# A change to a kernel

A Trainium2 kernel in raw Bass. Each change is traced through the code before it is run; then its result is given, and at the end why.

## The inputs

From the reference program:

~~~python
D_MODEL = 1024
BATCH = 1
SEQ = 256
DEPTH = 2
N_MIXERS = 4
EPS = 1e-6
Q_BLOCK = 128
CHUNK = 128
MLA_HEADS = 8
MLA_NOPE = 128
MLA_ROPE = 64
MLA_V = 128
MLA_Q_LORA = 384
MLA_KV_LORA = 256
ROPE_THETA = 10000.0
DIFF_HEADS = 8
DIFF_HD = D_MODEL // (2 * DIFF_HEADS)
MLSTM_HEADS = 8
MLSTM_QK = D_MODEL // 2 // MLSTM_HEADS
MLSTM_V = D_MODEL // MLSTM_HEADS
RET_HEADS = D_MODEL // 256
RET_QK = 256
RET_V = 2 * D_MODEL // RET_HEADS
FFN_HIDDEN = 2816
CONV_W = 3
DEPTH_2 = 1
ATT_HEADS = 8
ATT_HEAD_DIM = 128
ATT_WIDTH = ATT_HEADS * ATT_HEAD_DIM
MOBA_BLOCK = 256
MOBA_TOPK = 3
Q_CHUNK = 128
ROPE_THETA_2 = 500000.0
ROPE_DIM = ATT_HEAD_DIM // 4
GDN_HEADS = 8
GDN_KDIM = 128
GDN_VDIM = 128
GDN_KWIDTH = GDN_HEADS * GDN_KDIM
GDN_VWIDTH = GDN_HEADS * GDN_VDIM
CONV_WIDTH = 4
GDN_CHUNK = 64
NEG = -1e30
IN_COLS = int(sum(IN_SPLITS))
IN_OFFSETS = [int(o) for o in np.cumsum(IN_SPLITS)[:-1]]
_drawn_inputs = setup_inputs
def setup_inputs(seed=0):
    out = dict(first_inputs(seed))
    for name, value in second_inputs(seed + 1).items():
        if name != "x":
            out[name + "_2"] = value
    return out
def setup_inputs(seed=0):
    import zlib
    import numpy as np
    out = dict(_drawn_inputs(seed))
    spreads = {}
    factors = {'ffn_conv_b': 3.934, 'diff_subln_g': 4.383, 'gdn_norm_w_2': 3.041, 'post_norm_w_2': 2.798}
    for name, (base, spread) in spreads.items():
        noise = np.random.default_rng([zlib.crc32(name.encode()), seed]).standard_normal(out[name].shape)
        drawn = base * np.exp(spread * noise) if base else spread * noise
        out[name] = __import__('jax').numpy.asarray(drawn.astype(out[name].dtype))
    for name, factor in factors.items():
        out[name] = (out[name] * factor).astype(out[name].dtype)
    return out
~~~

## The kernel

This version passes the check below. Parts that the changes do not touch are left out, as marked.

~~~python
from contextlib import ExitStack
import math
import numpy as np
import concourse.bass as bass
from concourse import mybir
F32 = mybir.dt.float32
F32R = mybir.dt.float32r
ALU = mybir.AluOpType
ACT = mybir.ActivationFunctionType
AX = mybir.AxisListType
P = 128
TOK = 256
NT = TOK // P
D = 1024
KB = D // P
EPS = 1e-6
HEADS = 8
FFN = 2816
FFN_STEPS = FFN // (2 * P)
# ... lines 20 to 33 left out
def phases():
    every = {k: 1024 for k in range(6)}
    four = {k: 1024 for k in range(4)}
    ph = dict(
# ... lines 38 to 40 left out
        ffn0=Phase("ffn0", every, FFN_STEPS, (3,), (5,)),
        diff=Phase("diff", {k: 1024 for k in (2, 0, 1, 3)}, HEADS, (1, 3), (3,)),
        ffn1=Phase("ffn1", every, FFN_STEPS, (3,), (5,)),
        gates=Phase("gates", {4: KB * 16}, 1),
# ... lines 45 to 49 left out
    used = dict.fromkeys(range(6), 0)
    for p in ph.values():
        for k in p.widths:
            p.base[k] = used[k]
            used[k] += p.count
# ... lines 55 to 60 left out
def _vec(name, width):
    VEC[name] = (sum(w for _, w in VEC.values()), width)
for _n, _w in (("pre_gain", 5 * KB), ("q_gain", MLA_QB), ("kv_gain", MLA_KVB), ("sub_gain", 1),
               ("gdn_gain", 1), ("conv", HEADS * 12), ("ffn_conv", 2 * FFN_STEPS * 16),
# ... lines 65 to 69 left out
def _const(name, width):
    CONST[name] = (sum(w for _, w in CONST.values()), width)
# ... lines 72 to 99 left out
        both = np.concatenate([co, co], 1), np.concatenate([-si, si], 1)
# ... lines 101 to 111 left out
def lay_out(a):
# ... lines 113 to 129 left out
    put("ffn_conv", taps.reshape(2, 4, 2, FFN_STEPS, 2, P).transpose(5, 0, 3, 4, 2, 1))
# ... lines 131 to 144 left out
    down = np.concatenate([f["mla_w_dq"][0], f["mla_w_dkv"][0]], 1).reshape(KB, P, MLA_DOWN)
# ... lines 146 to 149 left out
    def heads(w, width):
        return w.reshape(-1, P, w.shape[1] // width, width).transpose(2, 1, 0, 3)
# ... lines 152 to 155 left out
    for layer in range(2):
        up = f["ffn_w_up"][layer].reshape(KB, P, 2, FFN_STEPS, 2, P)
        dn = f["ffn_w_down"][layer].reshape(FFN_STEPS, 2, P, D)
        parts = {2 * j + g: up[:, :, g, :, j].transpose(2, 1, 0, 3) for j in range(2) for g in range(2)}
        parts.update({4 + j: dn[:, j] for j in range(2)})
        chunks(f"ffn{layer}", parts)
# ... lines 162 to 171 left out
    chunks("gates", {4: w_in[:, o:o + 16].reshape(KB, P, 16).transpose(1, 0, 2)[None]})
# ... lines 173 to 177 left out
def build(nc, dram, y_out):
# ... lines 179 to 198 left out
    hn = sb("hn", [P, NT, D])
    junk = sb("junk", [P, 512])
    xh = sb("xh", [P, KB, TOK], F32R)
    xl = sb("xl", [P, KB, TOK], F32R)
# ... lines 203 to 213 left out
    W = [ctx.enter_context(nc.psum_tensor(f"work{k}", [P, 512], F32)) for k in range(4)]
    def cst(name, shape=None, **dims):
        o, w = CONST[name]
        return const[:, o:o + w] if shape is None else const[:, o:o + w].rearrange(shape, **dims)
    def vcol(name, at=0, width=None):
        o, w = VEC[name]
        if isinstance(at, int):
            return vec[:, o + at:o + at + (width or w)]
        return vec[:, bass.ds(at + o, width)]
# ... lines 223 to 226 left out
        return ap.unsqueeze(1).to_broadcast([P, n, ap.shape[1]])
    landed = [sem(f"landed{k}") for k in range(6)]
    high_done = [sem(f"high_done{k}") for k in range(6)]
    low_done = [sem(f"low_done{k}") for k in range(6)]
    used = [sem(f"used{k}") for k in range(6)]
    def load(sp, p, k, i):
        n, w = p.base[k] + i, p.widths[k]
        src = dram[f"w_{p.name}_{k}"]
        if not (isinstance(n, int) and n == 0):
            sp.wait_ge(low_done[k], n)
        at = slice(i * P, (i + 1) * P) if isinstance(i, int) else bass.ds(i * P, P)
        sp.dma_start(raw[k][:, 0:w], src[at, :]).then_inc(landed[k], 16)
    def split_high(act, p, k, i):
        n, w = p.base[k] + i, p.widths[k]
        if not (isinstance(n, int) and n == 0):
            act.wait_ge(used[k], n)
        act.wait_ge(landed[k], n * 16 + 16)
        act.activation(high[k][:, 0:w], raw[k][:, 0:w], ACT.Copy).then_inc(high_done[k], 1)
    def split_low(eng, is_gpsimd, p, k, i):
        n, w = p.base[k] + i, p.widths[k]
        if (k in p.gpsimd_low) != is_gpsimd:
            return
        eng.wait_ge(high_done[k], n + 1)
        eng.tensor_tensor(low[k][:, 0:w], raw[k][:, 0:w], high[k][:, 0:w], ALU.subtract).then_inc(low_done[k], 1)
    def refill(split, p, k, i):
        if not (isinstance(i, int) and i == p.count - 1):
            return split(p, k, i + 1)
        for q in p.after:
            if k in q.widths:
                return split(q, k, 0)
    def first_of_next(split, p):
        for q in p.after:
            for k in q.widths:
                if k not in p.widths:
                    split(q, k, 0)
    def hi_of(act):
        return lambda p, k, i: split_high(act, p, k, i)
    def lo_of(eng, is_gpsimd=False):
        return lambda p, k, i: split_low(eng, is_gpsimd, p, k, i)
    def chunk_ready(pe, p, k, i):
        pe.wait_ge(low_done[k], p.base[k] + i + 1)
    def mm3(pe, out, lhs, rhs, start, stop):
        pe.matmul(out, lhs[0], rhs[0], start=start, stop=False)
        pe.matmul(out, lhs[0], rhs[1], start=False, stop=False)
        return pe.matmul(out, lhs[1], rhs[0], start=False, stop=stop)
    def both(h, l, *at):
# ... lines 273 to 283 stand in the diff
            for half in range(2):
                c = half * 512
                last = mm3(pe, acc[:, 2 * t + half, :], (oh[:, t * P:(t + 1) * P], ol[:, t * P:(t + 1) * P]),
                           wslot(k, c, c + 512), start, stop)
        return last
    class Chain:
        def __init__(self, eng, s, per, i, seen=0):
            self.eng, self.s, self.per, self.at, self.k = eng, s, per, i * per + seen, 0
        def __call__(self, ins):
            ins.then_inc(self.s, 1)
            self.k += 1
            assert self.k <= self.per
            self.eng.wait_ge(self.s, self.at + self.k)
    def over(eng, count, body, peel_end=1):
        body(0)
        with eng.Fori(1, count - peel_end) as i:
            body(eng.snap(i))
        for i in range(count - peel_end, count):
            body(i)
    g = sems("g", "x tables const")
    n_ = sems("n", "hid sq mean root hn turned xh xl")
    h = sems("h", "qkev s mx sm e p pt ptev vev pv oh ol rope roped turned turned_ev")
    DIFF_SEEN, ATT_SEEN = HEADS, 2 * HEADS
    q_ = sems("q", "sq mean root upd gain")
    def evac_split_act(act, items, banks, base, s, turned=None):
        for p, (src, gain, h, l, bank) in enumerate(items):
            if turned:
                act.wait_ge(*turned(bank))
            if p >= banks:
                act.wait_ge(s["xl"], base + p - banks + 1)
            act.activation(h, src, ACT.Copy, scale=gain).then_inc(s["xh"], 1)
    def evac_split_dve(dve, items, base, s):
        for p, (src, gain, h, l, bank) in enumerate(items):
            dve.wait_ge(s["xh"], base + p + 1)
            dve.scalar_tensor_tensor(l, src, gain, h, ALU.mult, ALU.subtract).then_inc(s["xl"], 1)
# ... lines 319 to 336 stand in the diff
                act.wait_ge(n_["hid"], 2 * (n - 1) + t + 1)
            elif t == 0:
                act.wait_ge(g["x"], 16)
            act.activation(hn[:, t, :], hid[:, t, :], ACT.Square, accum_out=stat[:, t:t + 1]).then_inc(n_["sq"], 1)
    def pre_act_split(act, n):
        evac_split_act(act, x_items(n), 4, KB * n, n_, lambda bank: (n_["turned"], 4 * n + bank + 1))
    def pre_dve(dve, n):
# ... lines 344 to 350 stand in the diff
        evac_split_dve(dve, x_items(n), KB * n, n_)
    def pre_pool(pool, n):
        for t in range(NT):
            pool.wait_ge(n_["mean"], 2 * n + t + 1)
            pool.tensor_tensor(stat[:, 8 + t:9 + t], mean[:, t:t + 1], power[:, 0:1], ALU.pow).then_inc(n_["root"], 1)
    def post_act(act, n, p, k):
        act.wait_ge(used[k], p.base[k] + p.count)
        for t in range(NT):
            if t:
                act.wait_ge(q_["upd"], 2 * n + 1)
            act.activation(xh[:, 4 * t:4 * t + 4, :].rearrange("p b k -> p (b k)"),
                           acc[:, 2 * t:2 * t + 2, :].rearrange("p a b -> p (a b)"), ACT.Square,
                           accum_out=stat[:, 2 + t:3 + t]).then_inc(q_["sq"], 1)
    def post_dve(dve, n, p, k):
        dve.wait_ge(q_["gain"], 16 * (n + 1))
        dve.wait_ge(used[k], p.base[k] + p.count)
        for t in (1, 0):
            if t == 0:
                dve.wait_ge(q_["sq"], 2 * n + 1)
                dve.tensor_scalar(mean[:, 2:3], stat[:, 2:3], 1.0 / D, EPS, ALU.mult, ALU.add).then_inc(q_["mean"], 1)
            dve.tensor_tensor(hn[:, t, :], acc[:, 2 * t:2 * t + 2, :].rearrange("p a b -> p (a b)"), post_gain[:],
                              ALU.mult).then_inc(q_["upd"], 1)
        dve.wait_ge(q_["sq"], 2 * n + 2)
        dve.tensor_scalar(mean[:, 3:4], stat[:, 3:4], 1.0 / D, EPS, ALU.mult, ALU.add).then_inc(q_["mean"], 1)
        dve.wait_ge(q_["upd"], 2 * n + 2)
        for t in range(NT):
            dve.wait_ge(q_["root"], 2 * n + t + 1)
            dve.scalar_tensor_tensor(hid[:, t, :], hn[:, t, :], stat[:, 10 + t:11 + t], hid[:, t, :], ALU.mult,
                                     ALU.add).then_inc(n_["hid"], 1)
    def post_pool(pool, n):
        for t in range(NT):
            pool.wait_ge(q_["mean"], 2 * n + t + 1)
            pool.tensor_tensor(stat[:, 10 + t:11 + t], mean[:, 2 + t:3 + t], power[:, 0:1], ALU.pow).then_inc(q_["root"], 1)
        if n < 4:
            pool.wait_ge(q_["upd"], 2 * n + 2)
            pool.dma_start(post_gain[:], dram["post_gain"][n + 1]).then_inc(q_["gain"], 16)
    def start_sp(sp):
        sp.dma_start(hid[:], dram["x"].rearrange("(t p) d -> p t d", p=P)).then_inc(g["x"], 16)
        sp.dma_start(const[:, 0:P], dram["const"][:, 0:P]).then_inc(g["tables"], 16)
        sp.dma_start(vec[:], dram["vec"]).then_inc(g["tables"], 16)
    def start_later_sp(sp):
        sp.dma_start(const[:, P:NCONST], dram["const"][:, P:NCONST]).then_inc(g["const"], 16)
    def start_pool(pool):
        pool.dma_start(post_gain[:], dram["post_gain"][0]).then_inc(q_["gain"], 16)
    m = sems("m", "sq mean root cn turned xh xl krev rope_k qk")
    cqh, cql = sb("cqh", [P, MLA_QB, TOK], F32R), sb("cql", [P, MLA_QB, TOK], F32R)
# ... lines 397 to 405 left out
    def down_pe(pe):
        for b in range(KB):
            p, k = (ph["down_a"], b) if b < 6 else (ph["down_b"], b - 6)
            chunk_ready(pe, p, k, 0)
            if b == 0:
                pe.wait_ge(n_["xl"], KB)
            for t in range(NT):
                x = (xh[:, b, t * P:(t + 1) * P], xl[:, b, t * P:(t + 1) * P])
                mm3(pe, acc[:, t, 0:MLA_QL], x, wslot(k, 0, MLA_QL), b == 0, b == KB - 1)
                last = mm3(pe, acc[:, 2 + t, 0:320], x, wslot(k, MLA_QL, MLA_DOWN), b == 0, b == KB - 1)
            last.then_inc(used[k], 1)
        pe.wait_ge(m["cn"], 4)
        pe.wait_ge(m["rope_k"], 3)
        for src, bank, half in ((0, 0, 0), (1, 0, 1), (2, 1, 0), (3, 1, 1), (4, 2, 0), (5, 2, 1)):
            for t in range(NT):
                a = latent[:, t, src * P:(src + 1) * P] if src < 5 else rope_pad[:, t, :]
                last = pe.transpose(W[bank][:, half * TOK + t * P:half * TOK + (t + 1) * P], a, ident)
            if half:
                last.then_inc(m["turned"], 1)
    latent = sb("latent", [P, NT, 5 * P])
    def latent_items():
        def item(src, bank, half):
            h, l, gain = ((cqh, cql, vcol("q_gain", src, 1)) if src < 3 else (ckh, ckl, vcol("kv_gain", src - 3, 1)))
            b = src if src < 3 else src - 3
            return W[bank][:, half * TOK:(half + 1) * TOK], gain, h[:, b, :], l[:, b, :], bank
        return [item(0, 0, 0), item(2, 1, 0), item(4, 2, 0), item(1, 0, 1), item(3, 1, 1)]
    def down_act(act):
        split = hi_of(act)
        for k in range(2):
            refill(split, ph["down_a"], k, 0)
        act.wait_ge(used[1], 2)
        for t in range(NT):
            act.activation(hn[:, t, 0:MLA_QL], acc[:, t, 0:MLA_QL], ACT.Square, accum_out=stat[:, 4 + t:5 + t]).then_inc(m["sq"], 1)
        for t in range(NT):
            act.activation(hn[:, t, MLA_QL:MLA_QL + MLA_KVL], acc[:, 2 + t, 0:MLA_KVL], ACT.Square,
# ... lines 441 to 444 left out
        evac_split_act(act, latent_items(), 3, 0, m, lambda bank: (m["turned"], bank + 1))
        act.wait_ge(m["xl"], 3)
# ... lines 447 to 455 left out
        split = lo_of(dve)
# ... lines 457 to 480 left out
    def mla_pe(pe):
        def queries_keys(j):
            chunk_ready(pe, ph["mla"], 0, j)
            chunk_ready(pe, ph["mla"], 1, j)
            if isinstance(j, int) and j == 0:
                pe.wait_ge(m["xl"], 5)
# ... lines 487 to 489 left out
            project_t(pe, W[0][:, 0:TOK], 0, 256, 0, (cqh, cql), MLA_QB)
            project_t(pe, W[0][:, TOK:2 * TOK], 1, 256, 0, (ckh, ckl), MLA_KVB).then_inc(m["qk"], 1)
        def rotated_values(j):
            if not (isinstance(j, int) and j == 0):
                pe.wait_ge(h["vev"], j)
            project_t(pe, W[1][:, 0:TOK], 0, 256, P, (cqh, cql), MLA_QB).then_inc(used[0], 1)
            for t in range(NT):
                for b in range(MLA_KVB):
                    last = mm3(pe, W[1][:, TOK + t * P:TOK + (t + 1) * P],
                               (ckh[:, b, t * P:(t + 1) * P], ckl[:, b, t * P:(t + 1) * P]),
                               wslot(1, b * 256 + P, b * 256 + 256), b == 0, b == MLA_KVB - 1)
            last.then_inc(used[1], 1)
        def head(i):
            pe.wait_ge(h["qkev"], i + 1)
            pe.wait_ge(h["roped"], i + 1)
            first = isinstance(i, int) and i == 0
# ... lines 506 to 511 left out
            if not first:
                chunk_ready(pe, ph["mla"], 2, i - 1)
                pe.wait_ge(h["ol"], i)
                if isinstance(i, int) and i == 1:
                    rows_out(pe, 2, oh, ol, True, False).then_inc(used[2], 1)
                else:
                    rows_out(pe, 2, oh, ol, False, False).then_inc(used[2], 1)
# ... lines 519 to 541 left out
        rows_out(pe, 2, oh, ol, False, True).then_inc(used[2], 1)
    def mla_act(act):
        split = hi_of(act)
# ... lines 545 to 548 left out
        def head(i):
            first = isinstance(i, int) and i == 0
# ... lines 551 to 558 left out
            if not first:
# ... lines 560 to 571 left out
        refill(split, ph["mla"], 1, 0)
        over(act, HEADS, head, 2)
        refill(split, ph["mla"], 2, HEADS - 1)
    def mla_dve(dve):
        split = lo_of(dve)
        def rotate_queries(j):
            dve.wait_ge(used[1], ph["mla"].base[1] + j + 1)
            dve.tensor_tensor(qr_t[:], W[1][:, 0:TOK], cst("mla_rot"), ALU.mult).then_inc(h["roped"], 1)
        def take_values(j):
            if not (isinstance(j, int) and j == 0):
                dve.wait_ge(h["pv"], j)
            dve.tensor_copy(v_sb[:], W[1][:, TOK:2 * TOK].rearrange("p (t c) -> p t c", t=NT)).then_inc(h["vev"], 1)
        def head(i):
            first = isinstance(i, int) and i == 0
            more = not (isinstance(i, int) and i == HEADS - 1)
            chain = Chain(dve, h["sm"], 2, i)
            dve.wait_ge(h["s"], i + 1)
            chain(dve.tensor_reduce(soft[:, 0:2], W[2][:].rearrange("p (t k) -> p t k", t=NT), AX.X, ALU.max))
            dve.tensor_scalar(soft[:, 4:6], soft[:, 0:2], -MLA_SCALE, None, ALU.mult).then_inc(h["mx"], 1)
            for k in range(2):
                refill(split, ph["mla"], k, i)
            dve.wait_ge(h["e"], i + 1)
            chain(dve.reciprocal(soft[:, 12:14], soft[:, 8:10]))
            for t in range(NT):
                last = dve.tensor_scalar(prob[:, t, :], prob[:, t, :], soft[:, 12 + t:13 + t], None, ALU.mult)
            last.then_inc(h["p"], 1)
            if not first:
                refill(split, ph["mla"], 2, i - 1)
            if more:
                rotate_queries(i + 1)
                take_values(i + 1)
            else:
                first_of_next(split, ph["mla"])
            dve.wait_ge(h["oh"], i + 1)
            dve.tensor_tensor(ol[:], W[3][:, 0:TOK], oh[:], ALU.subtract).then_inc(h["ol"], 1)
        rotate_queries(0)
        take_values(0)
        over(dve, HEADS, head, 2)
        refill(split, ph["mla"], 2, HEADS - 1)
    f = [sems(f"f{j}", "g_mid v_mid g_tap v_tap gelu h32 hh hl") for j in range(2)]
    cg = [sb(f"cg{j}", [P, TOK]) for j in range(2)]
    cv = [sb(f"cv{j}", [P, TOK]) for j in range(2)]
    gelu = [sb(f"gelu{j}", [P, TOK]) for j in range(2)]
    h32 = [sb(f"h32_{j}", [P, TOK]) for j in range(2)]
    hh = [sb(f"hh{j}", [P, TOK], F32R) for j in range(2)]
    hl = [sb(f"hl{j}", [P, TOK], F32R) for j in range(2)]
# ... lines 618 to 630 stand in the diff
            rows_out(pe, 4 + j, hh[j], hl[j], start, stop).then_inc(used[4 + j], 1)
        def step(i):
            up(0, i)
            if not (isinstance(i, int) and i == 0):
                down(1, i - 1)
            up(1, i)
            down(0, i, start=isinstance(i, int) and i == 0)
        over(pe, FFN_STEPS, step)
        down(1, FFN_STEPS - 1, stop=True)
    def ffn_taps(layer, i, j, value, tap, lo_, hi_=None):
        at = layer * FFN_STEPS * 16 + (2 * j + value) * 4 + tap
        return vcol("ffn_conv", i * 16 + at, 1)
    def ffn_act(act, layer):
        p = (ph["ffn0"], ph["ffn1"])[layer]
# ... lines 645 to 650 stand in the diff
                if value and not (isinstance(i, int) and i + done == 0):
                    act.wait_ge(s["h32"], i + done)
# ... lines 653 to 663 stand in the diff
                act.wait_ge(used[4 + j], used_before(i, j))
            act.activation(hh[j][:], h32[j][:], ACT.Copy).then_inc(f[j]["hh"], 1)
        def used_before(i, j):
            return p.base[4 + j] + i
        def step(i):
            if isinstance(i, int) and i == FFN_STEPS - 1:
                first_of_next(split, p)
            block(0, i, lambda: None if isinstance(i, int) and i == 0 else refill(split, p, 5, i - 1))
            block(1, i, lambda: refill(split, p, 4, i))
        over(act, FFN_STEPS, step)
        refill(split, p, 5, FFN_STEPS - 1)
    def ffn_dve(dve, layer):
        p = (ph["ffn0"], ph["ffn1"])[layer]
        done = layer * FFN_STEPS
        split = lo_of(dve)
        def block(j, i):
            for value in range(2):
                bank, s = 2 * j + value, f[j]
                mid, tap, c = (s["g_mid"], s["v_mid"])[value], (s["g_tap"], s["v_tap"])[value], (cg, cv)[value][j]
                dve.wait_ge(mid, i + done + 1)
                dve.scalar_tensor_tensor(c[:, 1:TOK], W[bank][:, 0:TOK - 1], ffn_taps(layer, i, j, value, 0, 0),
                                         c[:, 1:TOK], ALU.mult, ALU.add).then_inc(tap, 1)
                dve.wait_ge(tap, 2 * (i + done) + 1)
                dve.scalar_tensor_tensor(c[:, 0:TOK - 1], W[bank][:, 1:TOK], ffn_taps(layer, i, j, value, 2, 0),
                                         c[:, 0:TOK - 1], ALU.mult, ALU.add).then_inc(tap, 1)
                refill(split, p, bank, i)
        def step(i):
            if isinstance(i, int) and i == FFN_STEPS - 1:
                first_of_next(split, p)
            block(0, i)
            if not (isinstance(i, int) and i == 0):
                refill(split, p, 5, i - 1)
            block(1, i)
            refill(split, p, 4, i)
        over(dve, FFN_STEPS, step)
        refill(split, p, 5, FFN_STEPS - 1)
    def ffn_pool(pool, layer):
        p = (ph["ffn0"], ph["ffn1"])[layer]
        done = layer * FFN_STEPS
        split = lo_of(pool, True)
        def hidden(j, i):
            s = f[j]
            pool.wait_ge(s["gelu"], i + done + 1)
            pool.wait_ge(s["v_tap"], 2 * (i + done) + 2)
            if not (isinstance(i, int) and i + done == 0):
                pool.wait_ge(s["hh"], i + done)
            pool.tensor_tensor(h32[j][:], gelu[j][:], cv[j][:], ALU.mult).then_inc(s["h32"], 1)
            pool.wait_ge(s["hh"], i + done + 1)
            pool.tensor_tensor(hl[j][:], h32[j][:], hh[j][:], ALU.subtract).then_inc(s["hl"], 1)
        def step(i):
            hidden(0, i)
            if not (isinstance(i, int) and i == 0):
                refill(split, p, 5, i - 1)
            refill(split, p, 0, i)
            refill(split, p, 1, i)
            hidden(1, i)
            refill(split, p, 2, i)
            refill(split, p, 3, i)
            refill(split, p, 4, i)
            if isinstance(i, int) and i == FFN_STEPS - 1:
                first_of_next(split, p)
        over(pool, FFN_STEPS, step)
        refill(split, p, 5, FFN_STEPS - 1)
    d = sems("d", "lam sq ms root on ot vtev vt")
    qz = [sb(f"qz{j}", [P, TOK]) for j in range(2)]
    lam = sb("lam", [P, 8])
    lam_prod = sb("lam_prod", [P, 2, 64])
    sub = sb("sub", [P, 1])
    onorm = sb("onorm", [P, NT, P])
    vt_sb = sb("vt_sb", [P, TOK])
    def diff_setup_dve(dve):
        for j in range(2):
            dve.memset(qz[j][:], 0.0)
        dve.tensor_scalar(sub[:], vcol("sub_gain"), 1.0 - LAM_INIT, None, ALU.mult)
        lp = vcol("lam").rearrange("p (a b c) -> p a b c", a=2, b=2)
        dve.tensor_tensor(lam_prod[:], lp[:, :, 0, :], lp[:, :, 1, :], ALU.mult).then_inc(d["lam"], 1)
        dve.wait_ge(d["lam"], 1)
        dve.tensor_reduce(lam[:, 0:2], lam_prod[:], AX.X, ALU.add).then_inc(d["lam"], 1)
        dve.wait_ge(d["lam"], 3)
        dve.tensor_tensor(lam[:, 4:5], lam[:, 3:4], lam[:, 2:3], ALU.subtract).then_inc(d["lam"], 1)
        dve.wait_ge(d["lam"], 4)
        dve.tensor_scalar(lam[:, 5:6], lam[:, 4:5], -LAM_INIT, None, ALU.add).then_inc(d["lam"], 1)
    def diff_setup_act(act):
# ... lines 747 to 756 stand in the diff
                pe.wait_ge(h["vev"], j + DIFF_SEEN)
            project_t(pe, W[1][:, 0:TOK], 2).then_inc(used[2], 1)
        def turn_values(j):
            pe.wait_ge(d["vtev"], j + 1)
            for t in range(NT):
                last = pe.transpose(W[1][:, t * P:(t + 1) * P], vt_sb[:, t * P:(t + 1) * P], ident)
            last.then_inc(d["vt"], 1)
        def turn_result(i):
            pe.wait_ge(d["on"], i + 1)
            for t in range(NT):
                last = pe.transpose(W[3][:, t * P:(t + 1) * P], onorm[:, t, :], ident)
            last.then_inc(d["ot"], 1)
        def add_output(i):
            chunk_ready(pe, ph["diff"], 3, i)
            pe.wait_ge(h["ol"], i + 1 + DIFF_SEEN)
            int_ = isinstance(i, int)
            rows_out(pe, 3, oh, ol, int_ and i == 0, int_ and i == HEADS - 1).then_inc(used[3], 1)
        def head(i):
            first = isinstance(i, int) and i == 0
            more = not (isinstance(i, int) and i == HEADS - 1)
            pe.wait_ge(h["qkev"], i + 1 + DIFF_SEEN)
            if not first:
                pe.wait_ge(h["ptev"], i + DIFF_SEEN)
            for j in range(2):
                for t in range(NT):
                    last = pe.matmul(W[2 + j][:, t * TOK:(t + 1) * TOK], qz[j][:, t * P:(t + 1) * P], k_sb[:],
                                     start=True, stop=True)
            last.then_inc(h["s"], 1)
            if more:
                values(i + 1)
            if not first:
                turn_result(i - 1)
            if more:
                for k in range(2):
                    queries_keys(i + 1, k)
            pe.wait_ge(h["p"], i + 1 + DIFF_SEEN)
            for t in range(NT):
                for b in range(NT):
                    last = pe.transpose(W[2][:, b * TOK + t * P:b * TOK + (t + 1) * P], prob[:, t, b * P:(b + 1) * P], ident)
            last.then_inc(h["pt"], 1)
            if not first:
                add_output(i - 1)
            if more:
                turn_values(i + 1)
                pe.wait_ge(h["qkev"], i + 2 + DIFF_SEEN)
# ... lines 802 to 819 left out
    def diff_act(act):
        split = hi_of(act)
        def take_qk(j):
            act.wait_ge(used[1], ph["diff"].base[1] + j + 1)
# ... lines 824 to 826 left out
        def take_values(j):
            act.wait_ge(used[2], ph["diff"].base[2] + j + 1)
            act.activation(vt_sb[:], W[1][:, 0:TOK], ACT.Copy).then_inc(d["vtev"], 1)
# ... lines 830 to 832 left out
        def head(i):
            first = isinstance(i, int) and i == 0
# ... lines 835 to 840 left out
            if not first:
                result_high(i - 1)
            if more:
                take_values(i + 1)
# ... lines 845 to 853 left out
            if not first:
# ... lines 855 to 864 left out
        take_values(0)
# ... lines 866 to 869 left out
    def diff_dve(dve):
        split = lo_of(dve)
        dist = cst("dist")
        def take_values(j):
            dve.wait_ge(d["vt"], j + 1)
            if not (isinstance(j, int) and j == 0):
                dve.wait_ge(h["pv"], j + DIFF_SEEN)
            dve.tensor_copy(v_sb[:], W[1][:, 0:TOK].rearrange("p (t c) -> p t c", t=NT)).then_inc(h["vev"], 1)
# ... lines 878 to 889 left out
        def head(i):
            first = isinstance(i, int) and i == 0
            more = not (isinstance(i, int) and i == HEADS - 1)
            if not first:
# ... lines 894 to 900 left out
            if not first:
# ... lines 902 to 914 left out
            if not first:
# ... lines 916 to 922 left out
            if not first:
                refill(split, ph["diff"], 3, i - 1)
            if more:
                take_values(i + 1)
# ... lines 927 to 929 left out
        take_values(0)
# ... lines 931 to 936 left out
    def diff_pool(pool):
        split = lo_of(pool, True)
# ... lines 939 to 941 left out
        def head(i):
            first = isinstance(i, int) and i == 0
            more = not (isinstance(i, int) and i == HEADS - 1)
            if not first:
# ... lines 946 to 952 left out
            if not first:
# ... lines 954 to 961 left out
    gate = {n: sb(f"gate_{n}", [P, HEADS, NT]) for n in
# ... lines 963 to 969 left out
    def gates_pe(pe):
        pe.wait_ge(n_["xl"], KB * 5)
        chunk_ready(pe, ph["gates"], 4, 0)
        for t in range(NT):
            for b in range(KB):
                last = mm3(pe, W[0][:, t * 16:(t + 1) * 16], (xh[:, b, t * P:(t + 1) * P], xl[:, b, t * P:(t + 1) * P]),
                           wslot(4, b * 16, (b + 1) * 16), b == 0, b == KB - 1)
        last.then_inc(used[4], 1)
        pe.wait_ge(z_["dve"], 5)
        pe.matmul(W[1][:, 0:16], cst("upper"), flat(gate["g"]), start=True, stop=True)
        pe.matmul(W[1][:, 16:32], cst("ones"), flat(gate["g"]), start=True, stop=True).then_inc(z_["pe"], 1)
        for c in range(2 * HEADS):
            last = pe.matmul(acc[:, c // 4, (c % 4) * P:(c % 4 + 1) * P], flat(gate["g"])[:, c:c + 1].to_broadcast([P, P]),
                             cst("upper"), start=True, stop=True)
        last.then_inc(z_["pe"], 1)
    def gates_act(act):
        act.wait_ge(z_["dve"], 1)
        act.activation(gate["th"][:], W[0][:, 0:32].rearrange("p (t x) -> p x t", t=NT)[:, 0:8, :], ACT.Tanh,
                       scale=0.5).then_inc(z_["act"], 1)
        act.wait_ge(z_["dve"], 3)
        act.activation(gate["e"][:], gate["abs"][:], ACT.Exp, scale=-1.0).then_inc(z_["act"], 1)
        act.activation(flat(gate["ea"]), vcol("a_log"), ACT.Exp).then_inc(z_["act"], 1)
        act.wait_ge(z_["act"], 2)
        act.activation(gate["ln"][:], gate["e"][:], ACT.Ln, bias=1.0).then_inc(z_["act"], 1)
        act.wait_ge(z_["dve"], 10)
        act.activation(gate["eg"][:], gate["cum"][:], ACT.Exp).then_inc(z_["act"], 1)
        act.activation(gate["kd"][:], gate["kdx"][:], ACT.Exp).then_inc(z_["act"], 1)
# ... lines 997 to 1001 left out
    def gates_dve(dve):
        dve.wait_ge(used[4], ph["gates"].base[4] + 1)
        dec = W[0][:, 0:32].rearrange("p (t x) -> p x t", t=NT)[:, 8:16, :]
        dve.tensor_tensor(gate["z"][:], dec, vcol("dt").rearrange("p (h t) -> p h t", t=NT), ALU.add).then_inc(z_["dve"], 1)
        dve.wait_ge(z_["dve"], 1)
        dve.tensor_scalar(gate["neg"][:], gate["z"][:], -1.0, None, ALU.mult).then_inc(z_["dve"], 1)
        dve.wait_ge(z_["dve"], 2)
        dve.tensor_tensor(gate["abs"][:], gate["z"][:], gate["neg"][:], ALU.max).then_inc(z_["dve"], 1)
        dve.wait_ge(z_["act"], 4)
        dve.scalar_tensor_tensor(gate["sp"][:], gate["z"][:], 0.0, gate["ln"][:], ALU.max, ALU.add).then_inc(z_["dve"], 1)
        dve.wait_ge(z_["dve"], 4)
        dve.scalar_tensor_tensor(gate["g"][:], gate["sp"][:], -1.0, gate["ea"][:], ALU.mult, ALU.mult).then_inc(z_["dve"], 1)
        dve.tensor_scalar(gate["beta"][:], gate["th"][:], 1.0, 0.5, ALU.add, ALU.mult).then_inc(z_["dve"], 1)
        dve.wait_ge(z_["dve"], 6)
        dve.tensor_scalar(gate["vbeta"][:], gate["beta"][:], 0.5, None, ALU.mult).then_inc(z_["dve"], 1)
        dve.tensor_scalar(gdn_gain[:], vcol("gdn_gain"), 0.5, None, ALU.mult).then_inc(z_["dve"], 1)
        dve.wait_ge(z_["pe"], 1)
        dve.tensor_copy(flat(gate["cum"]), W[1][:, 0:16]).then_inc(z_["dve"], 1)
        dve.wait_ge(z_["dve"], 9)
        dve.tensor_tensor(flat(gate["kdx"]), W[1][:, 16:32], flat(gate["cum"]), ALU.subtract).then_inc(z_["dve"], 1)
        dve.wait_ge(z_["act"], 5)
        dve.tensor_tensor(gate["bg"][:], gate["eg"][:], gate["beta"][:], ALU.mult).then_inc(z_["dve"], 1)
# ... lines 1024 to 1026 left out
    e_ = sems("e", "turned turned_v sums cums tv grown sq mean root tk back backev dd exp lu be kk mk mt mtev init_g bm init_v "
# ... lines 1028 to 1032 left out
    z2 = hn[:].rearrange("p t (h k) -> p (t h) k", k=TOK)
# ... lines 1034 to 1055 left out
    def quad(bank):
        return bank[:].rearrange("p (a k) -> p a k", a=4)
# ... lines 1058 to 1062 left out
    def gdn_block(pe, x, e, j, part):
# ... lines 1064 to 1069 left out
        for s in range(12 * part, 12 * part + 12):
            b, term = divmod(s, 3)
            l, r = ((high, xh), (high, xl), (low, xh))[term]
            last = pe.matmul(W[x][:, 0:TOK], l[slot][:, b * P:(b + 1) * P], r[:, b, :], start=(s == 0), stop=(s == 23))
        if part == 1:
            last.then_inc(used[slot], 1)
    def block_act(act, split, x, e, j):
        b_ = 2 * j + e
        p, slot, c = source(x, e, j)
        act.wait_ge(used[slot], p.base[slot] + c + 1)
# ... lines 1080 to 1093 left out
    def block_dve(dve, x, e, j):
        b_ = 2 * j + e
        if x < 3:
            dve.wait_ge(taps[x]["mid"], b_ + 1)
            for n, back in enumerate((1, 2, 3)):
# ... lines 1099 to 1112 left out
    def turn_pe(pe, j):
# ... lines 1114 to 1119 left out
        last.then_inc(e_["turned"], 1)
# ... lines 1121 to 1150 left out
    def squares_act(act, j, e):
        if e == 0:
            act.wait_ge(e_["turned"], j + 1)
# ... lines 1154 to 1168 left out
    def gate_at(name, j, step=1, chunk=None):
        v = flat(gate[name])
# ... lines 1171 to 1174 left out
        return v if chunk is None else v.rearrange("p (h t) -> p h t", t=NT)[:, :, chunk]
# ... lines 1176 to 1226 left out
        last = pool.tensor_tensor(dec_l[:], dec_l[:], repeat(cst("strict_lower"), 4), ALU.mult)
# ... lines 1228 to 1274 left out
    def att_start_pe(pe, part):
        for s in range(6 * part, 6 * part + 6):
            b, term = s // 3 % 8, s % 3
            if s < 48:
                t, k, o = s // 24, b // 4, b % 4 * TOK
                x, w = ((xh, high), (xh, low), (xl, high))[term]
                ops = x[:, b, t * P:(t + 1) * P], w[k][:, o:o + TOK]
                out, first, ended = W[0][:, t * TOK:(t + 1) * TOK], t == 0 and b in (0, 4), t == 1 and b in (3, 7)
            else:
                k, o = 2, b * P
                w, x = ((high, xh), (high, xl), (low, xh))[term]
                ops = w[k][:, o:o + P], x[:, b, :]
                out, first, ended = W[1][:, 0:TOK], b == 0, b == 7
            if first and term == 0:
                chunk_ready(pe, ph["att"], k, 0)
            last = pe.matmul(out, *ops, start=(b == 0 and term == 0), stop=(b == 7 and term == 2))
            if ended and term == 2:
                last.then_inc(used[k], 1)
# ... lines 1293 to 1361 left out
        split = hi_of(act)
# ... lines 1363 to 1392 left out
        split = hi_of(act)
# ... lines 1394 to 1453 left out
        split = lo_of(pool, True)
# ... lines 1455 to 1474 left out
        split = lo_of(pool, True)
# ... lines 1476 to 1498 left out
    def att_pe(pe):
        def queries_keys(j):
            if not is0(j):
                pe.wait_ge(h["qkev"], j + ATT_SEEN)
            for t in range(NT):
                for b in range(KB):
# ... lines 1505 to 1508 left out
                    last = mm3(pe, W[0][:, t * TOK:(t + 1) * TOK], (xh[:, b, t * P:(t + 1) * P], xl[:, b, t * P:(t + 1) * P]),
                               wslot(k, o, o + TOK), b == 0, b == KB - 1)
                    if t == NT - 1 and b % 4 == 3:
                        last.then_inc(used[k], 1)
        def values(j):
# ... lines 1514 to 1516 left out
            project_t(pe, W[1][:, 0:TOK], 2).then_inc(used[2], 1)
# ... lines 1518 to 1522 left out
        def turn(j):
# ... lines 1524 to 1529 left out
            last.then_inc(h["turned"], 1)
        def gates(j):
# ... lines 1532 to 1534 left out
            project_t(pe, B5[:, 0:TOK], 3).then_inc(used[3], 1)
# ... lines 1536 to 1564 left out
    def att_act(act):
        split = hi_of(act)
        def take_qk(j):
            act.wait_ge(used[1], ph["att"].base[1] + j + 1)
            act.activation(qk_row[:].rearrange("p a k -> p (a k)"), W[0][:], ACT.Copy).then_inc(h["qkev"], 1)
        def take_turned(j):
            act.wait_ge(h["turned"], j + 1)
            act.activation(qk_col[:].rearrange("p a k -> p (a k)"), B4, ACT.Copy).then_inc(h["turned_ev"], 1)
        def take_values(j):
            act.wait_ge(used[2], ph["att"].base[2] + j + 1)
            act.activation(vt_att[:], W[1][:, 0:TOK], ACT.Copy).then_inc(d["vtev"], 1)
        def gate_tanh(j):
            act.wait_ge(used[3], ph["att"].base[3] + j + 1)
# ... lines 1578 to 1580 left out
        def head(i):
# ... lines 1582 to 1595 left out
            if more:
                refill(split, ph["att"], 1, i + 1)
                take_turned(i + 1)
                take_values(i + 1)
# ... lines 1600 to 1604 left out
                gate_tanh(i + 1)
                refill(split, ph["att"], 3, i + 1)
        take_qk(0)
        refill(split, ph["att"], 0, 0)
        refill(split, ph["att"], 1, 0)
        take_values(0)
        refill(split, ph["att"], 2, 0)
        take_turned(0)
        gate_tanh(0)
        refill(split, ph["att"], 3, 0)
        over(act, HEADS, head, 2)
    def att_dve(dve):
        split = lo_of(dve)
        cos = cst("att_cos", "p (a r) -> p a r", a=4)
        sin = cst("att_sin", "p (a r) -> p a r", a=4)
        def rotate_rows(j):
            dve.wait_ge(h["qkev"], j + 1 + ATT_SEEN)
            rotate(dve, Chain(dve, h["rope"], 1, j), qk_row[:, :, 0:ROT], qk_row[:, :, 0:ROT], cos, sin, ROT // 2,
                   att_a, att_b).then_inc(h["roped"], 1)
        def take_values(j):
            dve.wait_ge(d["vt"], j + 1 + HEADS)
            if not is0(j):
                dve.wait_ge(h["pv"], j + ATT_SEEN)
            dve.tensor_copy(v_sb[:], W[1][:, 0:TOK].rearrange("p (t c) -> p t c", t=NT)).then_inc(h["vev"], 1)
        def gate_silu(j):
            dve.wait_ge(t_["zth"], j + 1)
            dve.scalar_tensor_tensor(zsilu[:], tanh_[3][:], 1.0, B5[:, 0:TOK], ALU.add, ALU.mult).then_inc(t_["zs"], 1)
        def head(i):
            more = not (isinstance(i, int) and i == HEADS - 1)
            if not more:
                first_of_next(split, ph["att"])
            chain = Chain(dve, h["sm"], 3, i, 7 * HEADS)
            dve.wait_ge(h["s"], i + 1 + ATT_SEEN)
            chain(dve.tensor_tensor(causal_prob[:], W[2][:, 0:3 * P], cst("causal"), ALU.add))
            for t in range(NT):
                a, b = KEYS[t]
                last = dve.tensor_reduce(soft[:, t:t + 1], causal_prob[:, a:b], AX.X, ALU.max)
            chain(last)
            dve.tensor_scalar(soft[:, 4:6], soft[:, 0:2], -ATT_SCALE, None, ALU.mult).then_inc(h["mx"], 1)
            dve.wait_ge(h["e"], i + 1 + ATT_SEEN)
            chain(dve.reciprocal(soft[:, 12:14], soft[:, 8:10]))
            for t in range(NT):
                a, b = KEYS[t]
                last = dve.tensor_scalar(causal_prob[:, a:b], causal_prob[:, a:b], soft[:, 12 + t:13 + t], None, ALU.mult)
            last.then_inc(h["p"], 1)
            if more:
# ... lines 1651 to 1657 stand in the diff
            if not is0(i):
                dve.wait_ge(h["oh"], i + ATT_SEEN)
                dve.wait_ge(h["ol"], i + ATT_SEEN)
# ... lines 1661 to 1666 stand in the diff
            refill(split, ph["att"], k, 0)
        take_values(0)
        refill(split, ph["att"], 2, 0)
        gate_silu(0)
        refill(split, ph["att"], 3, 0)
        over(dve, HEADS, head, 2)
    def att_pool(pool):
        split = lo_of(pool, True)
        def head(i):
            more = not (isinstance(i, int) and i == HEADS - 1)
            if more:
                for k in range(3):
                    refill(split, ph["att"], k, i + 1)
            else:
                first_of_next(split, ph["att"])
            pool.wait_ge(h["oh"], i + 1 + ATT_SEEN)
            at = slice(i, i + 1) if isinstance(i, int) else bass.ds(i, 1)
            pool.tensor_tensor(oal[:, at, :].rearrange("p a k -> p (a k)"), o32[:],
                               oah[:, at, :].rearrange("p a k -> p (a k)"), ALU.subtract).then_inc(h["ol"], 1)
            if more:
                refill(split, ph["att"], 3, i + 1)
        for k in range(4):
            refill(split, ph["att"], k, 0)
        over(pool, HEADS, head, 2)
    r_ = dict(tha=f[0]["g_mid"], thb=f[0]["v_mid"], mh=f[0]["hh"], ma=f[0]["g_tap"], mb=f[0]["v_tap"],
              sum=f[1]["g_tap"], ml=f[1]["v_tap"])
    ACT_SEEN, DVE_SEEN = 2 * FFN_STEPS, 4 * FFN_STEPS
    tha, thb = sb("tha", [P, TOK]), sb("thb", [P, TOK])
    mga, mgb = sb("mga", [P, TOK]), sb("mgb", [P, TOK])
    mg = sb("mg", [P, TOK])
    mgh, mgl = sb("mgh", [P, TOK], F32R), sb("mgl", [P, TOK], F32R)
    def out_pe(pe):
        def add_output(i, start=False, stop=False):
            chunk_ready(pe, ph["out"], 4, i)
            pe.wait_ge(r_["ml"], i + 1 + DVE_SEEN)
            rows_out(pe, 4, mgh, mgl, start, stop).then_inc(used[4], 1)
        def group(i):
            for k, x, freed in ((0, (xh, xl), (r_["tha"], ACT_SEEN)), (1, (xh, xl), (r_["thb"], ACT_SEEN)),
                                (2, (oah, oal), (r_["ma"], DVE_SEEN)), (3, (obh, obl), (r_["mb"], DVE_SEEN))):
                chunk_ready(pe, ph["out"], k, i)
                if not is0(i):
                    pe.wait_ge(freed[0], i + freed[1])
                project_t(pe, W[k][:, 0:TOK], k, x=x).then_inc(used[k], 1)
                if k == 1 and not is0(i):
                    add_output(i - 1, start=isinstance(i, int) and i == 1)
        pe.wait_ge(h["ol"], HEADS + ATT_SEEN)
# ... lines 1713 to 1719 left out
    def out_act(act):
        split = hi_of(act)
        def group(i):
            for k, (s, th) in enumerate(((r_["tha"], tha), (r_["thb"], thb))):
                act.wait_ge(used[k], ph["out"].base[k] + i + 1)
# ... lines 1725 to 1732 left out
            if not is0(i):
                act.wait_ge(used[4], ph["out"].base[4] + i)
# ... lines 1735 to 1737 left out
    def out_dve(dve):
        split = lo_of(dve)
        def group(i):
# ... lines 1741 to 1744 left out
            for k, (s, th, out, ready) in enumerate(((r_["ma"], tha, mga, r_["tha"]), (r_["mb"], thb, mgb, r_["thb"]))):
                dve.wait_ge(ready, i + 1 + ACT_SEEN)
                dve.wait_ge(used[2 + k], ph["out"].base[2 + k] + i + 1)
# ... lines 1748 to 1758 left out
        split = lo_of(pool, True)
# ... lines 1760 to 1771 left out
    def _(sp):
# ... lines 1773 to 1823 left out
        for t in range(NT):
            sp.wait_ge(n_["hid"], 8 + t + 1)
# ... lines 1826 to 1943 left out
~~~

## The check

Each version is built for the chip and then run in the instruction-level simulator with its race detector on. The run must end, and the outputs must be finite and agree with the reference within bounds. A version can fail by a data race, a semaphore race, a deadlock, NaN or inf, wrong values, a read of memory that it has not written, or a refusal by the build. The simulator fills memory that was never written with NaN and refuses most reads of bytes that still belong to an earlier tile.

## Change 1, to the kernel above

~~~diff
--- before.py
+++ after.py
@@ -273,11 +273,15 @@
         return h[at], l[at]
     def wslot(k, a, b):
         return high[k][:, a:b], low[k][:, a:b]
-    def project_t(pe, out, k, width=P, offset=0, x=None, blocks=KB):
+    SPLIT_ORDER = [0, 2, 4, 6, 1, 3, 5, 7]
+    def project_t(pe, out, k, width=P, offset=0, x=None, blocks=KB, arriving=None):
         x = x or (xh, xl)
-        for b in range(blocks):
+        order = range(blocks) if arriving is None else SPLIT_ORDER
+        for n, b in enumerate(order):
+            if arriving is not None:
+                pe.wait_ge(n_["xl"], KB * arriving + n + 1)
             o = b * width + offset
-            last = mm3(pe, out, wslot(k, o, o + P), (x[0][:, b, :], x[1][:, b, :]), b == 0, b == blocks - 1)
+            last = mm3(pe, out, wslot(k, o, o + P), (x[0][:, b, :], x[1][:, b, :]), n == 0, n == blocks - 1)
         return last
     def rows_out(pe, k, oh, ol, start, stop):
         for t in range(NT):
@@ -319,18 +323,18 @@
     def x_items(n):
         out = []
         for p in range(KB):
-            b = 2 * (p % 4) + p // 4
+            b = SPLIT_ORDER[p]
             out.append((W[b // 2][:, (b % 2) * TOK:(b % 2 + 1) * TOK], vcol("pre_gain", n * KB + b, 1),
                         xh[:, b, :], xl[:, b, :], b // 2))
         return out
     def pre_pe(pe, n):
-        pe.wait_ge(n_["hn"], 2 * n + 2)
-        for b in range(KB):
-            for t in range(NT):
+        for t in range(NT):
+            pe.wait_ge(n_["hn"], 2 * n + t + 1)
+            for b in range(KB):
                 last = pe.transpose(W[b // 2][:, (b % 2) * TOK + t * P:(b % 2) * TOK + (t + 1) * P],
                                     hn[:, t, b * P:(b + 1) * P], ident)
-            if b % 2:
-                last.then_inc(n_["turned"], 1)
+                if b % 2 and t == NT - 1:
+                    last.then_inc(n_["turned"], 1)
     def pre_act(act, n):
         for t in range(NT):
             if n:
@@ -344,7 +348,6 @@
         for t in range(NT):
             dve.wait_ge(n_["sq"], 2 * n + t + 1)
             dve.tensor_scalar(mean[:, t:t + 1], stat[:, t:t + 1], 1.0 / D, EPS, ALU.mult, ALU.add).then_inc(n_["mean"], 1)
-        for t in range(NT):
             dve.wait_ge(n_["root"], 2 * n + t + 1)
             dve.tensor_scalar(hn[:, t, :], hid[:, t, :], stat[:, 8 + t:9 + t], None, ALU.mult).then_inc(n_["hn"], 1)
     def pre_dve_split(dve, n):
@@ -618,13 +621,13 @@
     def ffn_pe(pe, layer):
         p = (ph["ffn0"], ph["ffn1"])[layer]
         done = layer * FFN_STEPS
-        pe.wait_ge(n_["xl"], KB * (2 * layer + 2))
         def up(j, i):
             for gate, bank in ((1, 2 * j), (0, 2 * j + 1)):
                 chunk_ready(pe, p, bank, i)
                 if not (isinstance(i, int) and i + done == 0):
                     pe.wait_ge(f[j]["g_tap"] if gate else f[j]["v_tap"], 2 * (i + done))
-                project_t(pe, W[bank][:, 0:TOK], bank).then_inc(used[bank], 1)
+                first = isinstance(i, int) and i == 0 and j == 0 and gate
+                project_t(pe, W[bank][:, 0:TOK], bank, arriving=2 * layer + 1 if first else None).then_inc(used[bank], 1)
         def down(j, i, start=False, stop=False):
             chunk_ready(pe, p, 4 + j, i)
             pe.wait_ge(f[j]["hl"], i + done + 1)
@@ -645,6 +648,7 @@
         done = layer * FFN_STEPS
         split = hi_of(act)
         def block(j, i, between):
+            last_step = isinstance(i, int) and i == FFN_STEPS - 1
             for value in range(2):
                 bank, s = 2 * j + value, f[j]
                 act.wait_ge(used[bank], p.base[bank] + i + 1)
@@ -653,11 +657,12 @@
                 act.activation((cg, cv)[value][j][:], W[bank][:, 0:TOK], ACT.Identity,
                                scale=ffn_taps(layer, i, j, value, 1, 0),
                                bias=ffn_taps(layer, i, j, value, 3, 0)).then_inc((s["g_mid"], s["v_mid"])[value], 1)
-                if value == 0:
+                if value == 0 or not last_step:
                     refill(split, p, bank, i)
             act.wait_ge(f[j]["g_tap"], 2 * (i + done) + 2)
             act.activation(gelu[j][:], cg[j][:], ACT.Gelu_apprx_tanh).then_inc(f[j]["gelu"], 1)
-            refill(split, p, 2 * j + 1, i)
+            if last_step:
+                refill(split, p, 2 * j + 1, i)
             between()
             act.wait_ge(f[j]["h32"], i + done + 1)
             if not (isinstance(i, int) and i + done == 0):
@@ -747,10 +752,10 @@
         act.wait_ge(d["lam"], 2)
         act.activation(lam[:, 2:4], lam[:, 0:2], ACT.Exp).then_inc(d["lam"], 1)
     def diff_pe(pe):
-        pe.wait_ge(n_["xl"], KB * 3)
         def queries_keys(j, k):
             chunk_ready(pe, ph["diff"], k, j)
-            project_t(pe, W[0][:, k * TOK:(k + 1) * TOK], k).then_inc(used[k], 1)
+            first = isinstance(j, int) and j == 0 and k == 0
+            project_t(pe, W[0][:, k * TOK:(k + 1) * TOK], k, arriving=2 if first else None).then_inc(used[k], 1)
         def values(j):
             chunk_ready(pe, ph["diff"], 2, j)
             if not (isinstance(j, int) and j == 0):
@@ -1651,7 +1656,6 @@
                 rotate_rows(i + 1)
                 refill(split, ph["att"], 0, i + 1)
                 refill(split, ph["att"], 1, i + 1)
-                take_values(i + 1)
                 refill(split, ph["att"], 2, i + 1)
             dve.wait_ge(h["pv"], i + 1 + ATT_SEEN)
             dve.wait_ge(t_["zs"], i + 1)
@@ -1661,6 +1665,7 @@
             dve.scalar_tensor_tensor(o32[:], W[2][:, 0:TOK], 0.5, zsilu[:], ALU.mult, ALU.mult).then_inc(t_["o"], 1)
             if more:
                 gate_silu(i + 1)
+                take_values(i + 1)
                 refill(split, ph["att"], 3, i + 1)
         rotate_rows(0)
         for k in range(2):
~~~

### Trace

1. The diff, hunk by hunk.
 - `project_t` gains `arriving`. With it, the blocks run in `SPLIT_ORDER` 0,2,4,6,1,3,5,7, and block n waits `n_["xl"]` at `KB * arriving + n + 1`.
 - `x_items` reads the same order from `SPLIT_ORDER`.
 - `pre_pe` puts t outermost, waits `n_["hn"]` per t, and increments `turned` at t = 1.
 - `pre_dve` merges its two loops over `mean`, `stat`, `hn`.
 - `ffn_pe` loses its opening wait on `xl`; the first gate projection into W[0] gets `arriving`.
 - `ffn_act` moves the high split of weight slot 2j+1 ahead of the gelu, except in the last step.
 - `diff_pe` loses its `xl` wait; `queries_keys(0, 0)` gets `arriving=2`.
 - `att_dve` moves `take_values(i + 1)` (W[1] to `v_sb`) behind `gate_silu(i + 1)`.

2. Block order and counts. For p = 0..7 the old formula `2 * (p % 4) + p // 4` gives 0,2,4,6,1,3,5,7, which is the list. In `ffn0`, `arriving` = 1, so the waits run 9, 10, ... 16; the old wait was 8·2 = 16. In `ffn1`, 25..32 against 32. In `diff`, 17..24 against 24. DVE increments `xl` once per item in that order, so block n's `xh` and `xl` are both written when the count is met. `start` is at n = 0 and `stop` at n = 7. The operand bytes and the accumulation flags hold.

3. `pre_pe` and `pre_dve`. For n = 0, PE transposes t = 0 of all eight blocks after `hn` >= 1, then t = 1 after `hn` >= 2. DVE writes `hn[:, 0, :]` after `root` 1, by which time ACT's Square on that row has finished (`sq` precedes `mean`, which precedes `root`). ACT may still be writing `hn[:, 1, :]`, which is disjoint. Could the merged loop lock? Pool's root t = 0 needs only mean t = 0, and ACT's sq t = 1 does not wait on `hn`. No cycle. `turned` still rises four times per call, bank order 0..3, each with both halves complete. This closes.

4. The early projection in `ffn0`. Is W[0] free when it starts? `project_t(pe, W[bank][:, 0:TOK], bank, ...)` with bank 0 writes columns 0..255 of W[0], bytes 0..1023 of a 2 KiB bank. The items sit in W[b // 2]: p = 0 is b = 0 in W[0] columns 0..255; p = 4 is b = 1 in W[0] columns 256..511. Block n = 0 waits only for `xl` >= 9, meaning item 0 alone has been taken. Items 1..7 may be pending, and item 4 still has to be read out of W[0].

5. The readers of item 4. `evac_split_act` at p = 4 does `act.wait_ge(s["xl"], base + p - banks + 1)`, which is 8 + 4 - 4 + 1 = 9. PE's first matmul waits for the same value 9. After it, ACT's read of W[0][:, 256:512] and PE's write of W[0][:, 0:256] have no edge between them. The next matmuls, n = 1, 2, 3, wait 10, 11, 12 and again write W[0]; item 4's `xl` is 13. DVE's `scalar_tensor_tensor` for item 4 waits `xh` 13 and reads the same bank half. Nothing makes it wait for PE, and PE waits for it only at n = 4.

6. Could another PE wait close this? Ahead of `project_t` stands `chunk_ready(pe, p, 0, 0)`, which needs `low_done[0]` for ffn0's chunk 0. In `mla_dve`, `refill(split, ph["mla"], k, i)` for k = 0 at the last head leads on to the next phase's chunk, if DVE owns that slot; this comes before the pre-norm either way. The tap wait is skipped at `i + done == 0`. Nothing there depends on item 4. The removed `pe.wait_ge(n_["xl"], 16)` was what held PE until every W bank had been read out.

7. Do disjoint columns suffice? The Trainium skill's page "PSUM — Partial Sum Buffer" says that a TensorE write and a ScalarE or VectorE access to the same bank and quadrant at once collide even at different addresses, and that guarding must go by bank. All 128 partitions are used on both sides, so every quadrant is shared. The kernel's own evacuation has that discipline: the p = 4 read waits until DVE has left the bank. The start flag clears bits and not data, so item 4's values would remain; the fault is the unordered bank access.

8. Same place in the other phases. `ffn1` repeats it with 25 on both sides. In `diff`, `queries_keys(0, 0)` writes W[0] after `xl` >= 17 while ACT's item 4 waits 17 too. Its prologue calls lie in left-out lines; should `values(0)` come first there, it would also read `xh` unguarded, but the printed lines do not settle that.

9. `ffn_act`. At i = 0, j = 0 the slot 1 split waits `used[1]` >= base + 1, already met, and the landing of chunk 1, whose load needs `low_done[1]` for chunk 0, consumed by PE already. It needs neither gelu nor the taps. A middle trip is alike. At i = 10 the old order remains. DVE's low split of slot 1 only receives its high part sooner. No fault.

10. `att_dve`. `take_values(i + 1)` waits `pv` at i + 1 + 16, the value of the wait printed directly before the output step, so the `v_sb` overwrite is still ordered. `gate_silu(i + 1)` needs `zth`, from ACT after PE's gates(i + 1). Whether PE needs `vev` before those gates is in left-out lines; undecided, and it comes after `ffn0` anyway.

11. Weighing. The operand waits are right, and the reordering of norms and splits holds. The W[0] overlap between PE's first projection and the item 4 evacuation is released by one and the same semaphore value, in every run of `ffn0`, and nothing later orders it. It is met before the attention question. The forecast is a race reported on PSUM bank W[0]; a pass would require a detector that compares bytes only.

Verdict before the run: it fails with a data race (chance of passing: 10 in 100).

### Result

The version failed with a data race.

~~~text
PsumBankConflict: PSUM bank conflict (core 0): Activation READ(work0) and the earlier PE WRITE(work0) both use PSUM bank 4, partitions 0-31, and nothing orders them: the earlier instruction is PE instruction #607 and engine Activation is only synchronized with PE instructions through #604.
Prior Instruction I-921 :  PE Matmult out=[dt.float32@work0_set:[[512, 128], [1, 256]]] in=[dt.float32r@xh_set:[[2048, 128], [1, 256]], dt.float32r@low0_set:[[1024, 128], [1, 128]]] start_tensor_calc=False stop_tensor_calc=False tile_size=(128, 128) tile_position=(0, 0) 
Current Instruction I-4429 : ACT Activation wait:S[n_xl]>=9 out=[dt.float32r@xh_set+256:[[2048, 128], [1, 256]]] in=[dt.float32@work0_set+256:[[512, 128], [1, 256]], 0, dt.float32@vec_set+9:[[807, 128], [1, 1]], 0] func=ActivationFunctionType.Copy  update:S[n_xh]++1
~~~

## Trying a fix

Step 5 already found this. `Activation READ(work0)` at column 256, waiting `S[n_xl]>=9`, is item 4's `ACT.Copy`; the PE write to columns 0..255 starts at the same 9. A repair can hold PE until `xl` 13, item 4's count, in `ffn0`, and likewise until 29 in `ffn1` and 21 in `diff`.

~~~diff
--- before.py
+++ after.py
@@ -280,5 +280,5 @@
         for n, b in enumerate(order):
             if arriving is not None:
-                pe.wait_ge(n_["xl"], KB * arriving + n + 1)
+                pe.wait_ge(n_["xl"], KB * arriving + max(n, KB // 2) + 1)
             o = b * width + offset
             last = mm3(pe, out, wslot(k, o, o + P), (x[0][:, b, :], x[1][:, b, :]), n == 0, n == blocks - 1)
~~~

At `xl` 13 DVE has finished item 4, and its own `xh` wait puts ACT's read before that, so W[0] has no pending reader. Items 5 to 7 lie in other banks. Evacuation needs nothing from this projection, so the later start adds no cycle. Blocks 5 to 7 keep their own counts. What remains is the unprinted prologue of `diff_pe` and the PE order around `gates` in attention, where a hidden fault could show. Chance of passing: 77 in 100.

The patched version passed the check.

The run confirms that waits of 13, 21 and 29 pass the check, and that no second fault shows there; it was not run on a chip. The patch cures the fault: PE enters W[0] only after ACT and DVE have read item 4. It gives up the overlap of blocks 0 to 3 with items 1 to 4, but keeps that of blocks 0 to 4 with items 5 to 7. The shared helper covers all three calls.

## Why change 1 failed

The deciding rule comes from the message and from the Trainium skill's PSUM page: different engines must be kept apart by bank and quadrant, even on disjoint columns. By that page overlapping accesses raise PSUM_COLLISION and colliding reads mostly return wrong data, so the results on a chip could be wrong (not run). Before the change, `pe.wait_ge(n_["xl"], KB * (2 * layer + 2))` protected the bank.

The trace in hindsight. The trace's forecast was right. Step 5 decided it, and step 7 supplied the bank rule. The patched version's pass settles, for the check, the doubt of step 10 about the moved `take_values` and that of step 8 about `values(0)`, since the patch touches neither. Both doubts rested on left-out lines, as did part of step 6 on who owns the slot. The same overlap in `ffn1` and `diff` (step 8) was not reached by the failing run; the patched version does not have it.

To carry over. When a wait for a whole evacuation is split into per-block waits, check besides the operands that every access of another engine to the output's PSUM bank in the same quadrants, its other column half included, is ordered with the matmuls that write there.
